# A change to a kernel

A Trainium2 kernel in raw Bass. Each change is traced through the code before it is run; then its result is given, and at the end why.

## The inputs

From the reference program:

~~~python
D_MODEL = 1024
BATCH = 1
SEQ = 2048
DEPTH = 1
DEC_BATCH = 1
DEC_SEQ = 256
PAST_LEN = 128
D_MIX = D_MODEL
D_HYENA = D_MIX // 2
HYENA_GROUPS = 8
HYENA_ORDER = 2
SHORT_CONV = 3
FILTER_BANDS = 16
FILTER_EMB = 1 + 2 * FILTER_BANDS
FILTER_HIDDEN = 64
N_DIR = 2
DECAY_MIN = -math.log(1e-2) / 1.5
DECAY_MAX = -math.log(1e-2) / 0.3
DECAY_SHIFT = 0.05
N_HEADS = 8
QK_NOPE = 64
QK_ROPE = 32
QK_HEAD = QK_NOPE + QK_ROPE
V_HEAD = 64
D_ATTN = N_HEADS * V_HEAD
Q_LORA = 256
KV_LORA = 128
ROPE_THETA = 10000.0
Q_BLOCK = 128
N_EXPERTS = 16
EC_CAPACITY = 2
D_EXPERT = 512
EPS = 1e-6
COL_HYENA = (HYENA_ORDER + 1) * D_HYENA
COL_Q = COL_HYENA + Q_LORA
COL_KV = COL_Q + KV_LORA
D_IN = COL_KV + QK_ROPE
kernel_name = "hymba_hyena_mla_ec_encoder"
~~~

The reference program's inputs, by name, type and shape:

~~~text
x_prompt: float32 [1, 2048, 1024]
x_sample: float32 [1, 256, 1024]
attn_norm: float32 [1, 1024]
w_in: float32 [1, 1024, 1952]
conv_w: float32 [1, 3, 1536]
conv_b: float32 [1, 1536]
filt_w1: float32 [1, 33, 64]
filt_b1: float32 [1, 64]
filt_w2: float32 [1, 64, 64]
filt_b2: float32 [1, 64]
filt_w3: float32 [1, 64, 2048]
filt_freq: float32 [1, 64]
filt_decay: float32 [1, 2, 2, 512]
hyena_bias: float32 [1, 2, 512]
q_a_norm: float32 [1, 256]
w_uq: float32 [1, 256, 768]
kv_a_norm: float32 [1, 128]
w_ukv: float32 [1, 128, 1024]
q_norm: float32 [1, 96]
k_norm: float32 [1, 96]
out_norm: float32 [1, 1024]
w_out: float32 [1, 1024, 1024]
mlp_norm: float32 [1, 1024]
w_router: float32 [1, 1024, 16]
w_gate: float32 [1, 16, 1024, 512]
w_up: float32 [1, 16, 1024, 512]
w_down: float32 [1, 16, 512, 1024]
~~~

## The kernel

This version passes the check below. Parts that the changes do not touch are left out, as marked.

~~~python
import math
from contextlib import ExitStack
import numpy as np
import concourse.bass as bass
from concourse import mybir
F32, F16, BF16 = mybir.dt.float32, mybir.dt.float16, mybir.dt.bfloat16
I32, U32 = mybir.dt.int32, mybir.dt.uint32
ALU = mybir.AluOpType
ACT = mybir.ActivationFunctionType
AX = mybir.AxisListType
P = 128
D = 1024
KD = D // P
GROUPS = (2048, 256)
T = sum(GROUPS)
NT = T // P
NTP = GROUPS[0] // P
DH = 512
CH = 3 * DH
QL, KVL, RD = 256, 128, 32
CM = QL + KVL + RD
NH, ND, QH, VH = 8, 64, 96, 64
E_N, FE = 16, 512
FEAT, FH = 33, 64
N2 = 64
EPS = 1e-6
CAPS = tuple(2 * n // E_N for n in GROUPS)
LG_GROUPS = 4
ROUNDS = 15
LG_ROWS = P // LG_GROUPS
LG_COLUMNS = (GROUPS[0] + 2 * GROUPS[1]) // LG_GROUPS
# ... lines 32 to 43 left out
    last = np.zeros((2, J // 2, N1, J, T1))
# ... lines 45 to 91 left out
    half = w * np.exp(-1j * np.pi * b / N1)
# ... lines 93 to 96 left out
        for at, sign in ((0, 1), (2, -1)):
            for m in range(2):
                out[at + m, j, 0, :, j], out[at + m, j, 1, :, j] = slots(w), slots(sign * other)
    for at, part in ((0, np.real), (2, np.imag)):
# ... lines 101 to 171 left out
TAKEN = []
def semaphores(nc, ctx, prefix):
    def sem(name):
        TAKEN.append(nc.alloc_semaphore(prefix + name))
        return TAKEN[-1]
# ... lines 177 to 188 left out
def copy_rows(eng, tile, ap, i, sem, store=False):
# ... lines 190 to 199 left out
def project(nc, io):
    W = T // 2
# ... lines 202 to 212 left out
    with ExitStack() as ctx:
        def sb(name, shape, dt=F32):
            return ctx.enter_context(nc.sbuf_tensor("pj_" + name, shape, dt))
        sem = semaphores(nc, ctx, "pj_")
        xT, xL = sb("xT", [P, KD, T], F16), sb("xL", [P, KD, T], F16)
# ... lines 218 to 227 left out
        eye = sb("eye", [P, P])
# ... lines 229 to 253 left out
        feats, arg, turns, h1, h2 = (view(R1, n * W, [2 * FEAT if n == 0 else P, W]) for n in range(5))
# ... lines 255 to 261 left out
        junk = squares[:, D + NH * VH:D + NH * VH + QL]
# ... lines 263 to 274 left out
        hT = [view(R2, 6656 + b * H2 * P, [QH, H2, P]) for b in range(2)]
        ps = ctx.enter_context(nc.psum_tensor("pj_ps", [P, 8, 512], F32))
# ... lines 277 to 279 left out
        pU = [ps[:, b, :] for b in range(2)]
# ... lines 281 to 284 left out
        pN = ps[:, 7, 3 * P:3 * P + 1]
# ... lines 286 to 297 left out
        x_turned, x_first, x_second = sem("x_turned"), sem("x_first"), sem("x_second")
# ... lines 299 to 318 left out
        def part_of(w, i):
            return w[:, i * KP:(i + 1) * KP, :]
        @block.sync
        def _(sp):
            copy_rows(sp, x[0], x_rows(0), 0, x_in[0])
            sp.dma_start(gainx, io["attn_norm"].to_broadcast([P, D])).then_inc(gain_in, 16)
            sp.dma_start(eye[:, :], io["tab_eye"]).then_inc(gain_in, 16)
# ... lines 326 to 445 left out
        def _(act):
# ... lines 447 to 451 left out
            def copy_xT(t):
                act.wait_ge(x_turned, t + 1)
                if t == 0:
                    act.wait_ge(x_sized, 3)
                for k in (slice(0, KD // 2), slice(KD // 2, KD)):
                    act.activation(xT[:, k, rows(t)], pX[t % 2][:, k, :], ACT.Copy, scale=x_scale[:, 0:1]).then_inc(x_first, 1)
            def copy_c(t):
# ... lines 459 to 461 left out
                act.activation(c[:, t, :], pC, ACT.Copy, scale=w_back["c"][:, 0:1]).then_inc(c_moved, 1)
# ... lines 463 to 473 left out
            def move_size(g):
                act.wait_ge(w_summed[g], 1)
                act.activation(w_each[g][:, :], pW[g], ACT.Copy, accum_out=w_size[g][:, 0:1]).then_inc(w_sized[g], 1)
# ... lines 477 to 482 left out
            def split_chunk(n):
# ... lines 484 to 487 left out
                act.activation(wH[n % 2][:, :, :], wch[:, :, :], ACT.Copy, scale=w_scale["u"][:, 0:1]).then_inc(wH_made, 1)
# ... lines 489 to 502 left out
            for i in range(C_PARTS):
                act.activation(part_of(wcH, i), part_of(wc, i), ACT.Copy, scale=w_scale["c"][:, 0:1]).then_inc(cH_made, 1)
# ... lines 505 to 549 left out
            def copy_cT(m):
# ... lines 551 to 553 left out
                act.activation(cT[m % 2][:, :, :], pT.rearrange("p (k t) -> p k t", k=3), ACT.Copy).then_inc(cT_ready, 1)
# ... lines 555 to 560 left out
            def move_k(m):
# ... lines 562 to 566 left out
                act.activation(v[m % 2], pK[:, :, ND:], ACT.Copy).then_inc(k_moved, 1)
# ... lines 568 to 574 left out
            def put(m, half):
                if half == 0 and m >= 2:
                    act.wait_ge(out_done[m % 2], 32 * (m // 2))
                for n in (2 * half, 2 * half + 1):
                    act.wait_ge(heads_turned, 4 * m + n + 1)
                    act.activation(hT[m % 2][:, 4 * n:4 * n + 4, :], pH[n % 2][0:QH, :, :], ACT.Copy).then_inc(hT_ready, 1)
                if half:
                    act.wait_ge(hT_ready, 4 * m + 4)
                    act.dma_start(io["QK"][:, :, rows(m)].rearrange("h d t -> d h t"), hT[m % 2]).then_inc(out_done[m % 2], 16)
# ... lines 584 to 621 left out
        def _(pe):
            def turn_x(t):
# ... lines 624 to 628 left out
                last.then_inc(x_turned, 1)
# ... lines 630 to 640 left out
            def add_squares(g, n):
                pe.wait_ge(w_squared[g], n)
                pe.matmul(pW[g], ones[:, :], w_sum[g][:, :], start=True, stop=True).then_inc(w_summed[g], 1)
# ... lines 644 to 656 left out
            for t in range(NT):
# ... lines 658 to 664 left out
                if t == 6:
                    pe.wait_ge(v_squared, 1)
                    pe.matmul(pN, ones[:, :], v_sq[:, :], start=True, stop=True).then_inc(v_summed, 1)
# ... lines 668 to 737 left out
        def _(dve):
            dve.memset(w1, 0.0).then_inc(cleared, 1)
            dve.memset(w2, 0.0).then_inc(cleared, 1)
            def norm(t):
# ... lines 742 to 744 left out
                if t >= 2:
                    dve.wait_ge(x_turned, t - 1)
# ... lines 747 to 752 left out
            def angles(n):
# ... lines 754 to 761 left out
                dve.tensor_scalar(turns, arg, 1 / (2 * math.pi), ROUND, ALU.mult, ALU.add).then_inc(f_chain, 1)
                dve.wait_ge(f_chain, at + 1)
                dve.tensor_scalar(turns, turns, ROUND, None, ALU.subtract).then_inc(f_chain, 1)
            def fold(n):
                at = F_STEPS * n + len(FCH) + 2
                for m, part in enumerate(TWO_PI):
                    dve.wait_ge(f_chain, at + m)
                    dve.scalar_tensor_tensor(arg, turns, -part, arg, ALU.mult, ALU.add).then_inc(f_chain, 1)
# ... lines 770 to 790 left out
            def bound_values():
                dve.wait_ge(v_summed, 1)
                dve.tensor_scalar(v_size[:, :], pN, KVL / V_MOST ** 2, 1e-30, ALU.mult, ALU.add).then_inc(v_sized, 1)
# ... lines 794 to 866 left out
            def add_squares(m):
                dve.wait_ge(heads_sq, m + 1)
                if m:
                    dve.wait_ge(with_eps2, 2 * m)
                for g in range(2):
                    heads = slice(NH * g, NH * g + NH)
                    dve.tensor_reduce(ss[:, heads], sq[:, heads, :], AX.X, ALU.add).then_inc(summed, 1)
            def norm_heads(m):
                xh = qk[m % 2]
                turn = xh[:, :, ND:]
# ... lines 877 to 888 left out
                dve.tensor_tensor(ra, turn, cos, ALU.mult).then_inc(chain, 1)
                dve.tensor_tensor(rb[:, :, 0:half], turn[:, :, half:], nsin, ALU.mult).then_inc(chain, 1)
                dve.tensor_tensor(rb[:, :, half:], turn[:, :, 0:half], sin, ALU.mult).then_inc(chain, 1)
                dve.wait_ge(chain, 7 * m + 7)
                dve.tensor_tensor(turn, ra, rb, ALU.add).then_inc(roped, 1)
# ... lines 894 to 924 left out
        at = (2 * d + order) * DH
        sp.dma_start(ahead["w3"][d * FH:(d + 1) * FH, :], io["filt_w3"][0, :, at:at + DH]).then_inc(landed, 16)
        sp.dma_start(ahead["decay"][:, d, :], io["filt_decay"][0, d, order:order + 1, :].to_broadcast([P, DH])).then_inc(landed, 16)
    for g, at in enumerate((0, NTP)):
# ... lines 929 to 937 left out
def attend(nc, io, z, ahead):
    L, LS = GROUPS
# ... lines 940 to 945 left out
    CW = 512
    NC = L // CW
# ... lines 948 to 970 left out
    with ExitStack() as ctx:
# ... lines 972 to 975 left out
        sem = semaphores(nc, ctx, "at_")
        eye = sb("eye", [P, P])
# ... lines 978 to 1044 left out
        def _(sp):
# ... lines 1046 to 1073 left out
            sp.dma_start(eye[:, :], io["tab_eye"]).then_inc(consts, 16)
# ... lines 1075 to 1157 left out
        def _(pe):
# ... lines 1159 to 1161 left out
            def slot(h, b, qb, j):
                if j == 0:
                    pe.wait_ge(split, SPLITS * h + pieces_until(("k", 0, qb if short(h) else NC - 1), ("q", 0, qb)))
# ... lines 1165 to 1177 left out
            def lead(h, b, qb, at):
                for j in slots_of(h, at):
                    slot(h, b, qb, j)
                if at == last_in(h):
                    pe.wait_ge(max_ready, NQ * h + qb + 1)
                    pe.transpose(pM[0][0:TQ, 0:P], mx[:, :], eye[:, :]).then_inc(max_turned, 1)
# ... lines 1184 to 1242 left out
        def _(dve):
# ... lines 1244 to 1257 left out
            def slot(h, qb, j):
# ... lines 1259 to 1266 left out
                dve.tensor_reduce(mxs[:, j // NC, j % NC:j % NC + 1], pM[j % 2][:, :], AX.X, ALU.max).then_inc(pM_free, 1)
# ... lines 1268 to 1375 left out
def first_stage(nc, io, s, order):
# ... lines 1377 to 1380 left out
    with ExitStack() as ctx:
# ... lines 1382 to 1385 left out
        sem = semaphores(nc, ctx, f"fs{order}_")
# ... lines 1387 to 1396 left out
        if closes:
            gin, zb, biased_y = sb("gin", [P, GB, 2, DH]), sb("zb", [P, DH]), sb("biased_y", [P, DH])
            pY = ps("pY")
# ... lines 1400 to 1475 left out
        def _(act):
# ... lines 1477 to 1490 left out
            def lag(i):
                b = i % 2
                if closes:
# ... lines 1494 to 1496 left out
                    act.activation(a[:, b, 0, :], pZ[:, 0, :], ACT.Copy).then_inc(z_moved, 1)
                if i >= 2:
                    act.wait_ge(a_out[b], 16 * (i // 2))
                for m in range(2):
                    act.wait_ge(a_made, 2 * i + m + 1)
                    act.activation(a[:, b, 2 + m, :], pA[m][:, i % AB, :], ACT.Copy).then_inc(a_moved, 1)
# ... lines 1503 to 1577 left out
        def _(dve):
# ... lines 1579 to 1584 left out
            def step(i):
# ... lines 1586 to 1593 left out
                if closes:
# ... lines 1595 to 1598 left out
                    dve.tensor_tensor(biased_y[:, :], pY[:, i % 2, :], zb[:, :], ALU.add).then_inc(closed, 1)
# ... lines 1600 to 1640 left out
def spectrum_products(nc, io, s, order):
# ... lines 1642 to 1648 left out
    with ExitStack() as ctx:
# ... lines 1650 to 1653 left out
        sem = semaphores(nc, ctx, f"sp{order}_")
# ... lines 1655 to 1661 left out
        xs = sb("xs", [P, 2, DH])
# ... lines 1663 to 1725 left out
        def _(act):
# ... lines 1727 to 1736 left out
            def move_x(n):
# ... lines 1738 to 1740 left out
                act.activation(xs[:, n % 2, :], pX[n % 2][:, :], ACT.Copy, scale=TAB_SCALE ** -2).then_inc(x_moved, 1)
            act.wait_ge(summed, 1)
            act.activation(each[:, 0:NT], pSum[:, 0:NT], ACT.Copy, accum_out=total[:, 0:1]).then_inc(totalled, 1)
            act.activation(each[:, NT:], pSum[:, NT:], ACT.Copy, accum_out=total[:, 1:2]).then_inc(totalled, 1)
# ... lines 1745 to 1841 left out
def merge(nc, io, s):
# ... lines 1843 to 1846 left out
    with ExitStack() as ctx:
# ... lines 1848 to 1851 left out
        sem = semaphores(nc, ctx, "mg_")
# ... lines 1853 to 1866 left out
        eye = sb("eye", [P, P])
# ... lines 1868 to 1871 left out
        junk = sb("junk", [P, D], BF16)
# ... lines 1873 to 1880 left out
        xT = s["hidden"][:, LG_COLUMNS:LG_COLUMNS + D].rearrange("p (k t) -> p k t", k=KD)
        pY, pX = ps("pY", [P, KD, P]), ps("pX", [P, KD, P])
        pU, pL, pV = ps("pU", [P, D]), ps("pL", [P, LG_ROWS]), ps("pV", [P, DH])
        eye_in, mgain_in, wr_cleared, wr_in = sem("eye_in"), sem("mgain_in"), sem("wr_cleared"), sem("wr_in")
# ... lines 1885 to 1896 left out
        x_turned, xT_ready, routed, lg_ready = sem("x_turned"), sem("xT_ready"), sem("routed"), sem("lg_ready")
# ... lines 1898 to 1911 left out
        def _(sp):
# ... lines 1913 to 1921 left out
            sp.dma_start(eye[:, :], io["tab_eye"]).then_inc(eye_in, 16)
# ... lines 1923 to 2009 left out
        def _(act):
# ... lines 2011 to 2029 left out
            def copy_xT(t):
                act.wait_ge(x_turned, t + 1)
                if t:
                    act.wait_ge(routed, t)
                for h in range(2):
                    act.activation(xT[:, 4 * h:4 * h + 4, :], pX[:, 4 * h:4 * h + 4, :], ACT.Copy).then_inc(xT_ready, 1)
            def copy_logits(t):
# ... lines 2037 to 2045 left out
                act.activation(to, of, ACT.Copy, scale=x_back[:, 0:1]).then_inc(lg_ready, 1)
            def high_x(t):
# ... lines 2048 to 2050 left out
                act.activation(parts[t % 2][:, 0, :], xn[:, t % 2, :], ACT.Copy).then_inc(x_high, 1)
# ... lines 2052 to 2055 left out
            def square_x(t):
# ... lines 2057 to 2065 left out
                act.activation(junk[:, :], x2[:, b, :], ACT.Square, scale=D ** -0.5, accum_out=mx[:, b:b + 1]).then_inc(x_squared, 1)
            def high_w(i):
# ... lines 2068 to 2070 left out
                act.activation(wH[i], places[i], ACT.Copy, scale=scaled_gain[:, i // 2:i // 2 + 1]).then_inc(wH_made, 1)
            act.wait_ge(w_summed, 1)
            act.activation(w_each[:, :], pW, ACT.Copy, scale=MOST ** -2, accum_out=w_size[:, 0:1]).then_inc(w_sized, 1)
# ... lines 2074 to 2108 left out
        def _(pe):
# ... lines 2110 to 2124 left out
            def turn_x(t):
# ... lines 2126 to 2132 left out
                last.then_inc(x_turned, 1)
# ... lines 2134 to 2161 left out
            pe.wait_ge(eye_in, 16)
# ... lines 2163 to 2179 left out
        def _(dve):
# ... lines 2181 to 2199 left out
            def add(t):
# ... lines 2201 to 2205 left out
                for h in range(2):
                    dve.scalar_tensor_tensor(x2[:, b, h * 512:(h + 1) * 512], pU[:, h * 512:(h + 1) * 512], w_back[:, 0:1],
                                             x[:, b, h * 512:(h + 1) * 512], ALU.mult, ALU.add).then_inc(added, 1)
            def norm_x(t):
                b = t % 2
                dve.wait_ge(root_x, t + 1)
                if t >= 2:
                    dve.wait_ge(x_turned, t - 1)
# ... lines 2214 to 2221 left out
            def leave_y(t):
                for h in range(2):
                    k = slice(4 * h, 4 * h + 4)
                    dve.wait_ge(yT_ready, 2 * t + h + 1)
                    dve.scalar_tensor_tensor(yL[t % 2][:, k, :], pY[:, k, :], Y_SCALE, yT[t % 2][:, k, :],
# ... lines 2227 to 2257 left out
SLOT_TILES = ((0, 0, P), (0, P, P), (1, 0, CAPS[1]))
NTOK = sum(n for _, _, n in SLOT_TILES)
PARTS = P // CAPS[1]
DOWN_ORDER = (0, 2, 1)
W_PARTS = 4
D_PARTS = 2
def moe(nc, io):
    with ExitStack() as ctx:
        def sb(name, dt=F32):
            return ctx.enter_context(nc.sbuf_tensor("mo_" + name, [P, len(SLOT_TILES), E_N], dt))
        chosen = {"gather": sb("gather", I32), "scatter": sb("scatter", I32)}
        sem = semaphores(nc, ctx, "mo_")
        weights = {"raw": ctx.enter_context(nc.sbuf_tensor("mo_raw", [P, 2, KD, FE], F32)),
                   "sums": ctx.enter_context(nc.sbuf_tensor("mo_sums", [P, W_PARTS], F32)),
                   "ones": ctx.enter_context(nc.sbuf_tensor("mo_ones", [P, P], F32)),
                   "tiny": ctx.enter_context(nc.sbuf_tensor("mo_tiny", [P, 2], F32)),
                   "size": ctx.enter_context(nc.sbuf_tensor("mo_size", [P, 4 + W_PARTS], F32)),
                   "x_scale": ctx.enter_context(nc.sbuf_tensor("mo_x_scale", [P, 1], F32))}
        for name, shape, dt in (("hi", [P, 2, KD, FE], F16), ("lo", [P, 2, KD, FE], F16), ("scale", [P, 1], F32)):
            weights[name] = [ctx.enter_context(nc.sbuf_tensor(f"mo_{name}{b}", shape, dt)) for b in range(2)]
        weights["down"] = ctx.enter_context(nc.sbuf_tensor("mo_down", [P, FE // P, D], F32))
        weights["down_in"] = [sem(f"down_in{i}") for i in range(D_PARTS)]
        weights["raw_in"] = [sem(f"raw_in{i}") for i in range(W_PARTS)]
# ... lines 2281 to 2284 left out
def load_gate_up(eng, io, weights, e, i):
    rows = slice(i % 2 * D // 2, (i % 2 + 1) * D // 2)
    in_ = io[("w_gate", "w_up")[i // 2]][0, e, rows, :]
    eng.dma_start(part_of(weights["raw"], i), in_.rearrange("(k p) f -> p k f", p=P)).then_inc(weights["raw_in"][i], 16)
def part_of(w, i):
    g, half = divmod(i, 2)
    return w[:, g, half * KD // 2:(half + 1) * KD // 2, :]
def square_part(act, weights, e, i, junk):
    act.wait_ge(weights["raw_in"][i], 16 * e + 16)
    if i == 0 and not (isinstance(e, int) and e == 0):
        act.wait_ge(weights["summed"], e)
    act.activation(junk, part_of(weights["raw"], i), ACT.Square, scale=1 / MOST,
                   accum_out=weights["sums"][:, i:i + 1]).then_inc(weights["squared"], 1)
def add_squares(pe, weights, out, e):
    pe.wait_ge(weights["squared"], W_PARTS * e + W_PARTS)
    if not (isinstance(e, int) and e == 0):
        pe.wait_ge(weights["sized"], e)
    pe.matmul(out, weights["ones"][:, :], weights["sums"][:, :], start=True, stop=True).then_inc(weights["summed"], 1)
def move_size(act, weights, total, e):
    act.wait_ge(weights["summed"], e + 1)
    if not (isinstance(e, int) and e == 0):
        act.wait_ge(weights["floored"], e)
    act.activation(weights["size"][:, 4:], total, ACT.Copy, accum_out=weights["size"][:, 0:1]).then_inc(weights["sized"], 1)
def find_scale(pool, weights, e, b):
    size, tiny = weights["size"], weights["tiny"]
    pool.wait_ge(weights["sized"], e + 1)
    if not (isinstance(e, int) and e == 0):
        pool.wait_ge(weights["powered"], e)
    pool.tensor_tensor(size[:, 1:2], size[:, 0:1], tiny[:, 0:1], ALU.add).then_inc(weights["floored"], 1)
    pool.wait_ge(weights["floored"], e + 1)
    if not early(e):
        pool.wait_ge(weights["lo_made"], W_PARTS * (e - 1))
    pool.tensor_tensor(weights["scale"][b][:, :], size[:, 1:2], tiny[:, 1:2], ALU.pow).then_inc(weights["powered"], 1)
def make_hi(act, weights, e, b, i):
    if i == 0:
        act.wait_ge(weights["powered"], e + 1)
        act.wait_ge(weights["squared"], W_PARTS * e + W_PARTS)
    act.activation(part_of(weights["hi"][b], i), part_of(weights["raw"], i), ACT.Copy, scale=weights["scale"][b][:, 0:1]
                   ).then_inc(weights["hi_made"], 1)
def make_lo(eng, weights, e, b, i):
    eng.wait_ge(weights["hi_made"], W_PARTS * e + i + 1)
    eng.scalar_tensor_tensor(part_of(weights["lo"][b], i), part_of(weights["raw"], i), weights["scale"][b][:, 0:1],
                             part_of(weights["hi"][b], i), ALU.mult, ALU.subtract).then_inc(weights["lo_made"], 1)
# ... lines 2328 to 2333 left out
def choose(nc, io, chosen, weights):
    NC, NJ = len(SLOT_TILES), NTP // 4 + 1
# ... lines 2336 to 2339 left out
    assert LG_GROUPS == 4 and GROUPS == (NP * P, NS * H) and CAPS == (2 * P, P // PARTS) and E_N == 16
    with ExitStack() as ctx:
# ... lines 2342 to 2345 left out
        sem = semaphores(nc, ctx, "ch_")
        eye = sb("eye", [P, P])
# ... lines 2348 to 2353 left out
        upto, sooner = (order[:, :].bitcast(F16)[:, n * P:(n + 1) * P] for n in range(2))
        same16 = sb("same16", [P, 8], F16)
        ones, eights = sb("ones", [P, P], F16), sb("eights", [P, P], F16)
        keep = [sb(f"keep{b}", [P, 2, 4, E_N], I32) for b in range(2)]
        cand = sb("cand", [P, 2, 3, E_N], I32)
        mask, mask_s = sb("mask", [P, NP, 3, E_N], F16), sb("mask_s", [P, NS, 3, E_N], F16)
        over, tied = sb("over", [P, NP + NS, E_N], F16), sb("tied", [P, NP + NS, E_N], F16)
        allowed, taken = sb("allowed", [P, NP + NS, E_N], F16), sb("taken", [P, NP + NS, E_N], F16)
        nothing = sb("nothing", [P, 2, E_N], F16)
        over_sum, tied_sum, taken_sum = sb("over_sum", [P, 2, E_N], F16), sb("tied_sum", [P, 4, E_N], F16), sb("taken_sum", [P, 4, E_N], F16)
        slot, slot_a, slot_b = (sb(n, [P, NP + NS, E_N], I32) for n in ("slot", "slot_a", "slot_b"))
        at_a, at_b = (sb(n, [P, NP + NS, E_N], F16) for n in ("at_a", "at_b"))
        in_a, in_b = (sb(n, [P, NP + NS, 2, 16, 8], F16) for n in ("in_a", "in_b"))
        own, listed = sb("own", [P, 2, 2, 16, 8]), sb("listed", [P, 2, 2, 16])
        spread = sb("spread", [P, NC, 2, 8, 16], F16)
        token = sb("token", [P, NC, E_N])
        pT = ps("pT", [P, 8, 4, LG_ROWS])[:, 8 - NJ:, :, :]
        logits = pT[:, :, :, 0:E_N]
        pN = ps("pN", [P, 512])
        pC = ps("pC", [P, 512])[:, 0:2 * 3 * E_N].rearrange("p (g j e) -> p g j e", g=2, j=3)
        pP = ps("pP", [P, 512])
        before, before_s = pP[:, 0:NP * E_N].rearrange("p (t e) -> p t e", e=E_N), pP[0:H, NP * E_N:(NP + NS) * E_N].rearrange("p (t e) -> p t e", e=E_N)
        pO = [ps(f"pO{g}", [P, 512])[:, 0:2 * P].rearrange("p (s b e) -> p s b e", s=2, b=16) for g in range(2)]
        pF = ps("pF", [P, 512])[:, 0:NC * E_N].rearrange("p (c e) -> p c e", c=NC)
# ... lines 2378 to 2388 left out
        def _(sp):
            sp.dma_start(eye[:, :], io["tab_eye"]).then_inc(loaded, 16)
# ... lines 2391 to 2395 left out
            for i in range(W_PARTS):
# ... lines 2397 to 2405 left out
            for i in range(W_PARTS):
# ... lines 2407 to 2411 left out
        def _(pool):
            pool.memset(ones[:, :], 1.0).then_inc(ones_made, 1)
            pool.memset(eights[:, :], float(CAPS[0] // CAPS[1])).then_inc(ones_made, 1)
            pool.memset(slot[:, :, :], 0).then_inc(ones_made, 1)
            pool.memset(nothing[:, :, :], 0.0).then_inc(ones_made, 1)
            pool.memset(weights["ones"][:, :], 1.0).then_inc(consts, 1)
            pool.wait_ge(consts, 1)
            pool.memset(weights["tiny"][:, 0:1], 1e-30).then_inc(consts, 1)
            pool.wait_ge(consts, 2)
# ... lines 2421 to 2427 stand in the diff
            pe.transpose(pT[:, 0, :, :].rearrange("p q e -> p (q e)"), lg[:, GROUPS[0] // LG_GROUPS:], eye[:, :])
            for n in range(4):
                last = pe.transpose(pT[:, 1:NJ, n, :], lg[:, n * P:(n + 1) * P], eye[:, :])
            last.then_inc(turned, 1)
# ... lines 2432 to 2464 left out
            for n in range(ROUNDS):
                count(n)
                if n == ROUNDS // 4:
                    add_squares(pe, weights, pN[:, 0:W_PARTS], 0)
# ... lines 2469 to 2480 left out
            last.then_inc(spotted, 1)
            pe.wait_ge(spread_made, 1)
            for c in range(NC):
                for g in range(2):
# ... lines 2485 to 2491 stand in the diff
            act.activation(ex[:, :, :, :], ex[:, :, :, :], ACT.Exp).then_inc(exps, 1)
            for i in range(W_PARTS):
                square_part(act, weights, 0, i, part_of(weights["hi"][0], i))
            move_size(act, weights, pN[:, 0:W_PARTS], 0)
            for i in range(W_PARTS):
                make_hi(act, weights, 0, 0, i)
            square_part(act, weights, 1, 0, part_of(weights["hi"][1], 0))
            act.wait_ge(tabs_in, 48)
            act.wait_ge(in_b_made, 1)
            for t in range(NP + NS):
# ... lines 2502 to 2510 stand in the diff
                ins.then_inc(sem, 1)
                dve.wait_ge(sem, n)
            over_experts = lambda x: x.unsqueeze(3).to_broadcast([P, NJ, 4, E_N])
# ... lines 2514 to 2524 left out
            def low_piece(n):
                i, k = divmod(n, 4)
                raw, hi, lo = (part_of(w, i)[:, k, :] for w in (weights["raw"], weights["hi"][0], weights["lo"][0]))
                dve.wait_ge(weights["hi_made"], i + 1)
                made = dve.scalar_tensor_tensor(lo, raw, weights["scale"][0][:, 0:1], hi, ALU.mult, ALU.subtract)
                if k == 3:
                    made.then_inc(weights["lo_made"], 1)
            def narrow(n):
# ... lines 2533 to 2549 left out
                dve.scalar_tensor_tensor(as_float(now[:, :, 1:, :]), pC, float(CAPS[0]), as_float(cand[:, :, :, :]), ALU.is_ge, ALU.mult
# ... lines 2551 to 2575 left out
            for p, t, of, g in lines:
                dve.scalar_tensor_tensor(allowed[p, t, :], (before, before_s)[g], float(CAPS[g]), tied[p, t, :], ALU.is_le, ALU.mult
# ... lines 2578 to 2583 left out
            for n in range(LOW_ROUNDS + 4, 4 * W_PARTS):
# ... lines 2585 to 2611 left out
            for c in range(NC):
# ... lines 2613 to 2621 left out
def experts(nc, io, chosen, weights):
    NC = len(SLOT_TILES)
    FT = FE // P
    starts = [sum(n for _, _, n in SLOT_TILES[:c]) for c in range(NC)]
    with ExitStack() as ctx:
# ... lines 2627 to 2630 left out
        sem = semaphores(nc, ctx, "ex_")
        hi, lo, wd = weights["hi"], weights["lo"], weights["down"]
        x_scale, scale, tiny = weights["x_scale"], weights["scale"], weights["tiny"]
        now_g = [sb(f"now_g{b}", [P, NC], I32) for b in range(2)]
        shares = [sb(f"shares{b}", [P, NC, E_N]) for b in range(2)]
        gates = [sb(f"gates{b}", [P, NC]) for b in range(2)]
        now_s = [sb(f"now_s{b}", [P, NC], I32) for b in range(2)]
        now_w = [sb(f"now_w{b}", [P, NC]) for b in range(2)]
        xs = [[sb(f"xs{b}{c}", [P, D]) for c in range(2)] for b in range(2)]
        x_both = [sb(f"x_both{b}", [P, 2 * KD, NTOK], F16) for b in range(2)]
        xT, xL = ([x[:, m * KD:(m + 1) * KD, :] for x in x_both] for m in range(2))
        both, back = sb("both", [P, 1]), [sb(f"back{b}", [P, 1]) for b in range(2)]
        si = sb("si", [P, 2, NTOK])
        hT = sb("hT", [P, FT, NTOK])
        hH, hL = sb("hH", [P, FT, NTOK], F16), sb("hL", [P, FT, NTOK], F16)
        wdH, wdL = sb("wdH", [P, FT, D], F16), sb("wdL", [P, FT, D], F16)
        junk, h_junk = sb("junk", [P, KD // 2 * FE], BF16), sb("h_junk", [P, NTOK], BF16)
        h_sums, h_size, h_scale = sb("h_sums", [P, FT]), sb("h_size", [P, 2 + FT]), sb("h_scale", [P, 1])
        d_sums, d_size, d_scale = sb("d_sums", [P, D_PARTS]), sb("d_size", [P, 2 + D_PARTS]), sb("d_scale", [P, 1])
        y_both, y_back = sb("y_both", [P, 1]), sb("y_back", [P, 1])
        ys = [[sb(f"ys{b}{c}", [P, D]) for c in range(NC)] for b in range(2)]
        for b in range(2):
            xs[b].append(ys[b][2][2 * CAPS[1]:3 * CAPS[1], :])
# ... lines 2654 to 2659 stand in the diff
        part = ys[0][2][CAPS[1]:2 * CAPS[1], 0:512]
        ticks = sem("ticks")
        listed_g, placed, gated = sem("listed_g"), sem("placed"), sem("gated")
        shared = [sem(f"shared{b}") for b in range(2)]
        gathered = [sem(f"gathered{b}") for b in range(2)]
        multiplied, backed = sem("multiplied"), sem("backed")
        x_turned, gate_made, up_made = [sem(f"x_turned{b}") for b in range(2)], sem("gate_made"), sem("up_made")
# ... lines 2667 to 2670 left out
            sem("d_squared"), sem("d_summed"), sem("d_sized"), sem("d_floored"), sem("d_powered"))
        hH_made, hL_made, dH_made, dL_made = sem("hH_made"), sem("hL_made"), sem("dH_made"), sem("dL_made")
        y_multiplied, y_backed = sem("y_multiplied"), sem("y_backed")
        scattered, halved = sem("scattered"), sem("halved")
# ... lines 2675 to 2680 stand in the diff
            with eng.Fori(1, E_N // 2 - 1) as i:
                step(2 * i, 0, 2)
                step(2 * i + 1, 1, 2)
            step(E_N - 2, 0, 1)
            step(E_N - 1, 1, 0)
# ... lines 2686 to 2692 stand in the diff
                    sp.dma_start_transpose(x_both[b][:, :, starts[c]:starts[c] + n], xs[b][c][0:n, :].bitcast(F16)
                                           ).then_inc(x_turned[b], 16)
            def step(e, b, more):
                if more:
                    turn(e + 1, 1 - b)
                if more == 2:
                    for i in range(W_PARTS):
                        sp.wait_ge(weights["lo_made"], W_PARTS * e + W_PARTS + i + 1)
                        load_gate_up(sp, io, weights, e + 2, i)
                if more:
# ... lines 2703 to 2709 stand in the diff
        def _(pool):
            pool.memset(mark[:, :], 0.0).then_inc(ticks, 1)
            pool.wait_ge(ticks, 1)
            def tick(n):
                pool.wait_ge(ticks, n + 1)
                pool.tensor_tensor(mark[:, 1:2], mark[:, 0:1], mark[:, 0:1], ALU.add).then_inc(ticks, 1)
# ... lines 2716 to 2728 stand in the diff
                                            ).then_inc(shared[b], 16)
            def scatter(e, b, left):
                if not begins(e):
                    pool.wait_ge(scattered, 16 * NC * e)
                for i, c in enumerate(DOWN_ORDER):
                    g, _, n = SLOT_TILES[c]
                    pool.wait_ge(y_ready, 2 * NC * e + 2 * i + 2)
                    tick((NC + 1) * (e + 1) - left + i)
# ... lines 2737 to 2739 left out
            def scale_h(e):
# ... lines 2741 to 2743 left out
                if not begins(e):
                    pool.wait_ge(y_backed, e)
                pool.tensor_tensor(h_scale[:, :], h_size[:, 1:2], tiny[:, 1:2], ALU.pow).then_inc(h_powered, 1)
            def scale_d(e):
# ... lines 2748 to 2750 left out
                if not begins(e):
                    pool.wait_ge(y_backed, e)
                pool.tensor_tensor(d_scale[:, :], d_size[:, 1:2], tiny[:, 1:2], ALU.pow).then_inc(d_powered, 1)
            def step(e, b, more):
                if not begins(e):
# ... lines 2756 to 2758 left out
                if not begins(e):
                    scatter(e - 1, 1 - b, 2 - more)
                scale_d(e)
# ... lines 2762 to 2767 stand in the diff
            scatter(E_N - 1, 1, 3)
            pool.wait_ge(scattered, 16 * NC * E_N)
        @block.scalar
        def _(act):
            def gate(e, b, f):
# ... lines 2773 to 2775 left out
                if not (begins(e) and f < 2):
                    act.wait_ge(h_ready, FT * e + f - 1)
                act.activation(si[:, f % 2, :], pG[f % 2][:, 0:NTOK], ACT.Silu, scale=back[b][:, 0:1]).then_inc(silued, 1)
            def square_h(e, f):
                act.wait_ge(h_ready, FT * e + f + 1)
                if f == 0 and not begins(e):
# ... lines 2782 to 2784 left out
                act.activation(h_junk[:, :], hT[:, f, :], ACT.Square, scale=1 / MOST, accum_out=h_sums[:, f:f + 1]
                               ).then_inc(h_squared, 1)
            def move_h(e):
                act.wait_ge(h_summed, e + 1)
                if not begins(e):
                    act.wait_ge(h_floored, e)
                act.activation(h_size[:, 2:], pH, ACT.Copy, accum_out=h_size[:, 0:1]).then_inc(h_sized, 1)
            def high_h(e):
                act.wait_ge(h_powered, e + 1)
                if not begins(e):
                    act.wait_ge(y_made, 2 * NC * e)
                act.activation(hH[:, :, :], hT[:, :, :], ACT.Copy, scale=h_scale[:, 0:1]).then_inc(hH_made, 1)
            def square_d(e, i, more):
                act.wait_ge(weights["down_in"][i], 16 * e + 16)
                if i == 0 and not begins(e):
                    act.wait_ge(d_summed, e)
                    if more:
                        act.wait_ge(weights["squared"], W_PARTS * e + 2 * W_PARTS)
                if i or not (begins(e) or more):
                    act.wait_ge(d_squared, D_PARTS * e + i)
                act.activation(junk[:, :].rearrange("p (k f) -> p k f", f=D), down_part(wd, i), ACT.Square, scale=1 / MOST,
                               accum_out=d_sums[:, i:i + 1]).then_inc(d_squared, 1)
            def move_d(e):
                act.wait_ge(d_summed, e + 1)
                if not begins(e):
                    act.wait_ge(d_floored, e)
                act.activation(d_size[:, 2:], pD, ACT.Copy, accum_out=d_size[:, 0:1]).then_inc(d_sized, 1)
            def square_w(e, i):
                if i == 0:
                    act.wait_ge(d_squared, D_PARTS * e - D_PARTS)
                else:
                    act.wait_ge(weights["squared"], W_PARTS * e + i)
                square_part(act, weights, e, i, junk[:, :].rearrange("p (k f) -> p k f", f=FE))
            def high_w(e, b, i):
                if i % 2 == 0 and not (isinstance(e, int) and e == 1):
                    act.wait_ge((gate_made, up_made)[i // 2], FT * (e - 1))
                make_hi(act, weights, e, b, i)
            def step(e, b, more):
                if more:
                    high_w(e + 1, 1 - b, 0)
                if not begins(e):
# ... lines 2826 to 2831 left out
                if not begins(e):
# ... lines 2833 to 2847 left out
                gate(e, b, 2)
                if more == 2:
                    square_w(e + 2, 3)
                square_h(e, 2)
# ... lines 2852 to 2857 stand in the diff
            high_h(E_N - 1)
        @block.tensor
        def _(pe):
            def product(e, b, f, g, more=0):
                out, done, free = ((pG, gate_made, silued), (pU, up_made, h_ready))[g]
                if not (begins(e) and f < 2):
                    pe.wait_ge(free, FT * e + f - 1)
                if f == 1 and g and not begins(e):
                    pe.wait_ge(y_ready, 2 * NC * (e - 1) + 4)
                if f == 0 and not g and not begins(e) and more:
                    pe.wait_ge(weights["sized"], e + 2)
                if f == 1 and not g and not begins(e):
# ... lines 2870 to 2872 left out
                if f == 0:
                    pe.wait_ge(weights["lo_made"], W_PARTS * e + 2 * g + 2)
                for k in range(KD):
                    for w, x in ((hi, xT), (hi, xL), (lo, xT)):
                        last = pe.matmul(out[f % 2][:, 0:NTOK], w[b][:, g, k, f * P:(f + 1) * P], x[b][:, k, :],
                                         start=(k == 0 and w is hi and x is xT), stop=(k == KD - 1 and w is lo))
                last.then_inc(done, 1)
            def add_h(e):
                pe.wait_ge(h_squared, FT * e + FT)
                if not begins(e):
                    pe.wait_ge(h_sized, e)
                pe.matmul(pH, weights["ones"][:, :], h_sums[:, :], start=True, stop=True).then_inc(h_summed, 1)
            def add_d(e):
                pe.wait_ge(d_squared, D_PARTS * e + D_PARTS)
                if not begins(e):
                    pe.wait_ge(d_sized, e)
                pe.matmul(pD, weights["ones"][:, :], d_sums[:, :], start=True, stop=True).then_inc(d_summed, 1)
            def down(e):
# ... lines 2891 to 2893 left out
                def of_prompt(c):
                    n = SLOT_TILES[c][2]
                    for half in range(2):
                        if not begins(e):
                            pe.wait_ge(y_ready, 2 * NC * (e - 1) + 4 * c + 1 + half)
                        for f in range(FT):
                            for m, (h, w) in enumerate(pairs):
                                last = pe.matmul(pY[c][0:n, half * 512:(half + 1) * 512], h[:, f, starts[c]:starts[c] + n],
# ... lines 2902 to 2905 left out
                at, n = starts[2], CAPS[1]
                for r in range(2):
                    for m, (h, w) in enumerate(pairs):
                        for j in range(4):
                            f, half = 2 * (j // 2) + r, j % 2
                            last = pe.matmul(pU[1][n * j:n * j + n, :], h[:, f, at:at + n],
                                             w[:, f, half * 512:(half + 1) * 512], start=(r == 0 and m == 0),
                                             stop=(r == 1 and m == 2))
                            if r and m == 2 and j >= 2:
# ... lines 2915 to 2921 stand in the diff
                product(e, b, 0, 1)
                product(e, b, 1, 0)
                if not begins(e):
                    down(e - 1)
                add_d(e)
                product(e, b, 1, 1)
                product(e, b, 2, 0)
                product(e, b, 2, 1)
                if more == 2:
# ... lines 2931 to 2936 stand in the diff
        @block.vector
        def _(dve):
            def place_gather(e, b):
                dve.tensor_copy(now_g[b][:, :], chosen["gather"][:, :, bass.ds(e, 1)].rearrange("p c e -> p (c e)")
                                ).then_inc(listed_g, 1)
            def keep_gates(e, b):
# ... lines 2943 to 2946 left out
                dve.tensor_copy(gates[b][0:CAPS[1], 2:3], shares[b][0:CAPS[1], 2, bass.ds(e, 1)]).then_inc(gated, 1)
            def place(e, b):
# ... lines 2949 to 2951 left out
                if not early(e):
                    dve.wait_ge(scattered, 16 * NC * (e - 1))
# ... lines 2954 to 2958 left out
                dve.tensor_scalar(now_w[b][0:CAPS[1], 2:3], gates[b][0:CAPS[1], 2:3], y_back[0:CAPS[1], 0:1], None,
                                  ALU.mult).then_inc(placed, 1)
            def find_back(e, b):
                dve.wait_ge(weights["powered"], e + 1)
                if not begins(e):
# ... lines 2964 to 2969 left out
            def close(e, b, f):
                dve.wait_ge(silued, FT * e + f + 1)
                dve.wait_ge(up_made, FT * e + f + 1)
                if f == 0 and not begins(e):
                    dve.wait_ge(hL_made, e)
                dve.scalar_tensor_tensor(hT[:, f, :], pU[f % 2][:, 0:NTOK], back[b][:, 0:1], si[:, f % 2, :],
                                         ALU.mult, ALU.mult).then_inc(h_ready, 1)
            def low_h(e):
                dve.wait_ge(hH_made, e + 1)
                dve.scalar_tensor_tensor(hL[:, :, :], hT[:, :, :], h_scale[:, 0:1], hH[:, :, :], ALU.mult, ALU.subtract
                                         ).then_inc(hL_made, 1)
            def high_d(e, i):
                if i == 0:
                    dve.wait_ge(d_powered, e + 1)
                    if not begins(e):
                        dve.wait_ge(y_made, 2 * NC * e)
# ... lines 2986 to 2990 left out
            def leave_sample(e, b):
                n = SLOT_TILES[2][2]
                for h in range(2):
                    half = slice(h * 512, (h + 1) * 512)
                    dve.wait_ge(y_made, 2 * NC * e + h + 3)
                    dve.wait_ge(y_ready, 2 * NC * e + h + 2)
                    dve.tensor_scalar(part[0:n, :], pU[1][n * h:n * h + n, :], now_w[b][0:n, 2:3], None, ALU.mult
                                      ).then_inc(halved, 1)
                    dve.wait_ge(halved, 2 * e + h + 1)
                    dve.scalar_tensor_tensor(ys[b][2][0:n, half], pU[1][n * (2 + h):n * (2 + h) + n, :],
                                             now_w[b][0:n, 2:3], part[0:n, :], ALU.mult, ALU.add).then_inc(y_ready, 1)
            def leave(e, b, c, h):
                n, half = SLOT_TILES[c][2], slice(h * 512, (h + 1) * 512)
                dve.wait_ge(y_made, 2 * NC * e + 4 * c + h + 1)
                dve.tensor_scalar(ys[b][c][0:n, half], pY[c][0:n, half], now_w[b][0:n, c:c + 1], None, ALU.mult
                                  ).then_inc(y_ready, 1)
            def step(e, b, more):
                last, other = e - 1, 1 - b
                goes = not begins(e)
# ... lines 3010 to 3036 left out
                low_d(e, 0)
                close(e, b, 2)
                low_d(e, 1)
# ... lines 3040 to 3046 stand in the diff
            dve.wait_ge(placed, 2 * E_N)
            for h in range(2):
                leave(E_N - 1, 1, 0, h)
# ... lines 3050 to 3085 left out
def build(nc, io, phases=PHASES):
# ... lines 3087 to 3095 left out
    io = {name: nc.dram_tensor("in_" + name, laid_shape(name), F32, kind="ExternalInput").ap() for name in INPUTS}
    for name, a in tables().items():
        arrays[name] = a
        io[name] = nc.dram_tensor(name, a.shape, F32, kind="ExternalInput").ap()
    for name, shape in SCRATCH.items():
        io[name] = nc.dram_tensor("s_" + name, shape, F32, kind="Internal").ap()
    for name, L in (("y_prompt", GROUPS[0]), ("y_sample", GROUPS[1])):
        io[name] = nc.dram_tensor(name, (1, L, D), F32, kind="ExternalOutput").ap()
# ... lines 3104 to 3106 left out
~~~

## The check

Each version is built for the chip and then run in the instruction-level simulator with its race detector on. The run must end, and the outputs must be finite and agree with the reference within bounds. A version can fail by a data race, a semaphore race, a deadlock, NaN or inf, wrong values, a read of memory that it has not written, or a refusal by the build. The simulator fills memory that was never written with NaN and refuses most reads of bytes that still belong to an earlier tile.

## Change 1, to the kernel above

~~~diff
--- before.py
+++ after.py
@@ -2421,7 +2421,6 @@
             pool.memset(weights["tiny"][:, 1:2], -0.5).then_inc(consts, 1)
             pool.wait_ge(consts, 3)
             find_scale(pool, weights, 0, 0)
-            find_scale(pool, weights, 1, 1)
         @block.tensor
         def _(pe):
             pe.wait_ge(loaded, 32)
@@ -2485,7 +2484,6 @@
                     last = pe.matmul(pF[:, c, 8 * g:8 * g + 8], spread[:, c, g, :, :].rearrange("p a b -> p (a b)"), same16[:, :],
                                      start=True, stop=True)
             last.then_inc(found, 1)
-            add_squares(pe, weights, pN[:, 0:W_PARTS], 1)
         @block.scalar
         def _(act):
             act.wait_ge(chain, 2)
@@ -2502,9 +2500,6 @@
                 n = P if t < NP else H
                 spots = in_b[0:n, t, :, :, :].rearrange("p g b e -> p (g b e)")
                 act.activation(spots, spots, ACT.Copy, scale=ids[0:n, t:t + 1]).then_inc(numbered, 1)
-            for i in range(1, W_PARTS):
-                square_part(act, weights, 1, i, part_of(weights["hi"][1], i))
-            move_size(act, weights, pN[:, 0:W_PARTS], 1)
         @block.vector
         def _(dve):
             def step(ins, sem, n):
@@ -2654,6 +2649,11 @@
         pG = [ps(f"pG{r}", [P, 512]) for r in range(2)]
         pU = [ps(f"pU{r}", [P, 512]) for r in range(2)]
         pY = [ps(f"pY{c}", [P, D]) for c in range(2)]
+        first_turned = [pY[c][:, :].bitcast(F16).rearrange("p (k t) -> p k t", t=P) for c in range(2)]
+        first_turned.append(pU[1][:, :].bitcast(F16)[:, 0:2 * KD * CAPS[1]].rearrange("p (k t) -> p k t", t=CAPS[1]))
+        eye, eye16 = hT[:, 0, 0:P], junk[:, 0:P].bitcast(F16)
+        eye_in, eye_made, first_made = sem("eye_in"), sem("eye_made"), [sem(f"first_made{c}") for c in range(NC)]
+        first_in, first_high, first_low = [sem(f"first_in{c}") for c in range(NC)], sem("first_high"), sem("first_low")
         pN = pG[0][:, NTOK:NTOK + W_PARTS]
         pH, pD = (pG[1][:, at:at + n] for at, n in ((NTOK, FT), (NTOK + 4, D_PARTS)))
         mark = sb("mark", [P, 2])
@@ -2675,6 +2675,8 @@
         block = ctx.enter_context(nc.Block())
         def begins(e):
             return isinstance(e, int) and e == 0
+        def turns(e, b):
+            return 24 * e + 24 * b
         def over_experts(eng, step):
             step(0, 0, 2)
             step(1, 1, 2)
@@ -2686,7 +2688,7 @@
         @block.sync
         def _(sp):
             def turn(e, b):
-                sp.wait_ge(gathered[b], 24 * e - 24 * b + 48)
+                sp.wait_ge(gathered[b], turns(e, b))
                 if e >= 2:
                     sp.wait_ge(up_made, FT * (e - 1))
                 for c, (_, _, n) in enumerate(SLOT_TILES):
@@ -2703,7 +2705,7 @@
                     for i in range(D_PARTS):
                         sp.wait_ge(dL_made, D_PARTS * e + i + 1)
                         load_down(sp, io, weights, e + 1, i)
-            turn(0, 0)
+            sp.dma_start(eye, io["tab_eye"]).then_inc(eye_in, 16)
             for e in range(E_N):
                 step(e, e % 2, 2 if e < E_N - 2 else E_N - 1 - e)
         @block.gpsimd
@@ -2716,13 +2718,17 @@
             def gather(e, b):
                 pool.wait_ge(listed_g, e + 1)
                 if not early(e):
-                    pool.wait_ge(x_turned[b], 24 * e - 24 * b)
+                    if isinstance(e, int) and e == 2:
+                        for made in first_made:
+                            pool.wait_ge(made, 1)
+                    else:
+                        pool.wait_ge(x_turned[b], turns(e - 2, b))
                     pool.wait_ge(gated, e - 1)
                 tick(e if isinstance(e, int) and e < 3 else (NC + 1) * e - 9)
                 for c, (_, _, n) in enumerate(SLOT_TILES):
                     pool.indirect_dma_start(out=xs[b][c][0:n, :], out_offset=None, in_=io["XN"],
                                             in_offset=bass.IndirectOffsetOnAxis(ap=now_g[b][0:n, c:c + 1], axis=0)
-                                            ).then_inc(gathered[b], 16)
+                                            ).then_inc(first_in[c] if begins(e) else gathered[b], 16)
                 for c, (_, _, n) in enumerate(SLOT_TILES):
                     pool.indirect_dma_start(out=shares[b][0:n, c, :], out_offset=None, in_=io["AF"],
                                             in_offset=bass.IndirectOffsetOnAxis(ap=now_g[b][0:n, c:c + 1], axis=0)
@@ -2762,6 +2768,7 @@
                 if more == 2:
                     find_scale(pool, weights, e + 2, b)
             gather(0, 0)
+            find_scale(pool, weights, 1, 1)
             gather(1, 1)
             over_experts(pool, step)
             scale_h(E_N - 1)
@@ -2852,6 +2859,12 @@
                 if more == 2:
                     move_size(act, weights, pN, e + 2)
                 gate(e, b, 3)
+            for i in range(1, W_PARTS):
+                square_part(act, weights, 1, i, part_of(weights["hi"][1], i))
+            move_size(act, weights, pN, 1)
+            for c, (_, _, n) in enumerate(SLOT_TILES):
+                act.wait_ge(first_made[c], 1)
+                act.activation(xT[0][:, :, starts[c]:starts[c] + n], first_turned[c][:, 0:KD, :], ACT.Copy).then_inc(first_high, 1)
             over_experts(act, step)
             square_h(E_N - 1, 3)
             move_h(E_N - 1)
@@ -2915,7 +2928,11 @@
                                 last.then_inc(y_made, 1)
                 of_prompt(1)
             def step(e, b, more):
-                pe.wait_ge(x_turned[b], 24 * e - 24 * b + 48)
+                if begins(e):
+                    pe.wait_ge(first_high, NC)
+                    pe.wait_ge(first_low, NC)
+                else:
+                    pe.wait_ge(x_turned[b], turns(e, b))
                 product(e, b, 0, 0, more)
                 if not begins(e):
                     add_h(e - 1)
@@ -2931,6 +2948,15 @@
                     add_squares(pe, weights, pN, e + 2)
                 product(e, b, 3, 0)
                 product(e, b, 3, 1)
+            pe.wait_ge(eye_made, 1)
+            for c, (_, _, n) in enumerate(SLOT_TILES):
+                at = 2 * CAPS[1] if c == 2 else 0
+                pe.wait_ge(first_in[c], 16)
+                for k in range(2 * KD):
+                    last = pe.transpose(first_turned[c][:, k, :], xs[0][c][0:n, :].bitcast(F16)[:, k * P:(k + 1) * P], eye16[at:at + n, at:at + n])
+                last.then_inc(first_made[c], 1)
+                if c == 0:
+                    add_squares(pe, weights, pN, 1)
             over_experts(pe, step)
             add_h(E_N - 1)
             down(E_N - 1)
@@ -3040,7 +3066,12 @@
                 close(e, b, 3)
             place_gather(0, 0)
             place_gather(1, 1)
+            dve.wait_ge(eye_in, 16)
+            dve.tensor_copy(eye16, eye).then_inc(eye_made, 1)
             find_back(0, 0)
+            for c, (_, _, n) in enumerate(SLOT_TILES):
+                dve.wait_ge(first_made[c], 1)
+                dve.tensor_copy(xL[0][:, :, starts[c]:starts[c] + n], first_turned[c][:, KD:, :]).then_inc(first_low, 1)
             over_experts(dve, step)
             low_h(E_N - 1)
             place(E_N - 1, 1)
~~~

### Trace

1. Hunks in order.
- H1, choose/pool: drops `find_scale(pool, weights, 1, 1)` (sized, powered, floored).
- H2, choose/pe: drops `add_squares(..., 1)` (squared, sized, summed, choose's pN).
- H3, choose/act: drops `square_part` of expert 1, parts 1 to 3, and `move_size(..., 1)`.
- H4, experts: new `first_turned` (f16 views of pY[0], pY[1], pU[1]), `eye` in hT, `eye16` in junk, and semaphores eye_in, eye_made, first_made[c], first_in[c], first_high, first_low.
- H5: `turns(e, b) = 24e + 24b`.
- H6, sp `turn`: the wait on gathered[b] uses `turns`.
- H7, sp: `turn(0, 0)` is replaced by a DMA into `eye`.
- H8, pool `gather`: new waits; expert 0's row gathers increment first_in[c].
- H9, pool: `find_scale(..., 1, 1)` between the first two gathers.
- H10, act: moved squares and `move_size`, then copies of `first_turned[c][:, 0:KD, :]` into xT[0].
- H11, pe `step`: expert 0 waits on first_high and first_low.
- H12, pe: 3 x 16 transposes, with `add_squares(pN, 1)` after c = 0.
- H13, dve: copy of eye into eye16, then copies of `first_turned[c][:, KD:, :]` into xL[0].

2. Counts of gathered and x_turned. Each gather or turn adds 3 x 16 = 48. Slot 0 now receives nothing from expert 0, so its total after expert e is 48(e/2) = 24e: 48 at e = 2, 192 at e = 8, 336 at e = 14. Slot 1 after odd e holds 48(e+1)/2 = 24e + 24: 48 at e = 1, 384 at e = 15. `turns` gives exactly these. Pool waits on `turns(e - 2, b)`: 48 at e = 3 (turn 1), 48 at e = 4 (turn 2), 336 at e = 15 (turn 13). All match.

3. The e == 2 branch of `gather`. Is e a Python int there? `over_experts` calls `step(0, 0, 2)` and `step(1, 1, 2)` with ints, and the existing `tick(e if isinstance(e, int) and e < 3 ...)` treats e = 2 as an int. The call of `gather` inside `step` is left out. Gather 2 rewrites xs[0], whose readers are now the PE transposes; it waits for every first_made[c] >= 1, which the last transpose of each tile raises on completion. Matmuls complete in program order, so the overwrite follows the reads.

4. Shapes and banks of first_turned. pY[c] is [128, 1024] fp32, 4096 bytes per partition, two banks of 2048. As f16 it has 2048 elements, viewed [128, 16, 128]; each k takes 256 bytes. So k 0 to 7 fill the first bank and k 8 to 15 the second. pU[1] is [128, 512] fp32, 2048 bytes, one bank. CAPS[1] = 2 x 256 / 16 = 32, so 2 x 8 x 32 = 512 f16 elements, viewed [128, 16, 32], 64 bytes per k. Here k 0 to 7 are bytes 0 to 511 and k 8 to 15 are bytes 512 to 1023, both in the same bank, on all 128 partitions.

5. Legality of the transposes. Input f16, identity f16, output f16; runs are of even length on 4-byte boundaries. For c = 2, xs[0][2] is `ys[0][2][64:96]`, and `at = 64` gives `eye16[64:96, 64:96]`, an identity block starting on the same partition. Do c = 2 (row tile at 64) and the full-height transposes share a bank? No: c = 2 writes pU[1] alone, and `add_squares` writes pN in pG[0]. The PSUM reads at f16 are element-aligned.

6. Readers of first_turned. ScalarE: `act.wait_ge(first_made[c], 1)` then `act.activation(xT[0][...], first_turned[c][:, 0:KD, :], ACT.Copy)`. VectorE: `dve.wait_ge(first_made[c], 1)` then `dve.tensor_copy(xL[0][...], first_turned[c][:, KD:, :])`. Both wait for the TensorE writes. For c = 0 and c = 1 step 4 puts the two reads in different banks, so they may overlap. For c = 2 both read the single bank of pU[1]. Does anything order them? ScalarE before its copy waits on raw_in, summed, floored and first_made; VectorE waits on eye_in, powered (plus lines left out in `find_back`, issued before any copy) and first_made. first_high and first_low are waited on only by TensorE in the printed lines; neither loop waits on the other's semaphore. Both c = 2 copies are released by the same increment of first_made[2]. The Trainium skill, "PSUM — Partial Sum Buffer", states that two different engines on one bank and quadrant at once raise a collision error, a ScalarE read against a VectorE read included, even at disjoint columns. This is an unordered PSUM bank conflict.

7. eye and eye16. The DMA writes `hT[:, 0, 0:P]`; VectorE reads it after eye_in >= 16. The next writer of hT[:, 0] is `close(0, 0, 0)`, after up_made >= 1, which follows the transposes, which follow eye_made. eye16 is read by TensorE after eye_made >= 1. The next writers of junk are `square_d` and `square_w` in ScalarE's steps. Are the transposes done by then? ScalarE has already waited on first_made[0], [1] and [2] in its prelude, so the identity is no longer needed. The moved squares write into `hi[1]`, not junk.

8. Moved scale chain for expert 1. squared stands at 5 after choose; parts 1 to 3 bring it to 8. `add_squares` waits squared >= 8 and sized >= 1, and raises summed to 2. `move_size` waits summed >= 2 and floored >= 1, and raises sized to 2. `find_scale` waits sized >= 2, powered >= 1, and raises floored and powered to 2. Is there a cycle? TensorE needs first_in[0], from gather(0, 0), issued before Pool blocks; ScalarE's squares need only raw_in[i] >= 32, from loads in choose. gather(1, 1) is merely delayed. The chain resolves. pN shares a bank with pG[0]; `product(0, 0, 0, 0)` follows first_high >= 3, which ScalarE raises after `move_size` in its strict FIFO, and summed >= 2 precedes that read.

9. Later writers. pU[1] is next written by `product(0, 0, 1, 1)` and pY by `down(0)`, both after first_high >= 3 and first_low >= 3, each with `start` on its first matmul. x_both[0] is rewritten by `turn(2, 0)` after up_made >= 4, as before. Dropping `turn(0, 0)` removes its wait on gathered[0], replaced by first_in[c]. `make_hi(1)` waits powered >= 2 and squared >= 8 before overwriting hi[1].

10. Weighing. Counts, shapes, identity lifetime and the scale chain hold, so no deadlock or refusal is foreseen. The one open fault is step 6: two engines read the one bank of pU[1] with no semaphore between them, an absence of order that holds on every schedule. The forecast is failure by a data race, as a PSUM bank conflict at the c = 2 copies.

Verdict before the run: it fails with a data race (chance of passing: 22 in 100).

### Result

The version failed with a data race.

~~~text
PsumBankConflict: PSUM bank conflict (core 0): Activation READ(ex_pU1) and the earlier DVE READ(ex_pU1) both use PSUM bank 3, partitions 0-31, and nothing orders them: the earlier instruction is DVE instruction #2263 and engine Activation is only synchronized with DVE instructions through #2258.
Prior Instruction I-32906 : DVE TensorCopy wait:S[ex_first_made2]>=1 out=[dt.float16@ex_x_both0_set+2560:[[4608, 128], [288, 8], [1, 32]]] in=[dt.float16@ex_pU1_set+256:[[1024, 128], [1, 256]]]  update:S[ex_first_low]++1
Current Instruction I-30546 : ACT Activation wait:S[ex_first_made2]>=1 out=[dt.float16@ex_x_both0_set+256:[[4608, 128], [288, 8], [1, 32]]] in=[dt.float16@ex_pU1_set:[[1024, 128], [1, 256]], 0, 1, 0] func=ActivationFunctionType.Copy  update:S[ex_first_high]++1
~~~

## Trying a fix

Step 6 found this: after `S[ex_first_made2]>=1`, DVE TensorCopy I-32906 and Activation I-30546 both read `ex_pU1`, bank 3, unordered. A repair must order them. VectorE waiting on `first_high` suits because ScalarE's prelude is fully printed; the other tiles split by bank.

~~~diff
--- before.py
+++ after.py
@@ -3072,4 +3072,6 @@
             for c, (_, _, n) in enumerate(SLOT_TILES):
                 dve.wait_ge(first_made[c], 1)
+                if c == 2:
+                    dve.wait_ge(first_high, NC)
                 dve.tensor_copy(xL[0][:, :, starts[c]:starts[c] + n], first_turned[c][:, KD:, :]).then_inc(first_low, 1)
             over_experts(dve, step)
~~~

ScalarE raises `first_high` to 3 when its read of `pU[1]` completes, so VectorE's read follows it. The new wait closes no cycle: ScalarE's prelude needs the scale chain and `first_made`, never `first_low`, and VectorE raises `eye_made` beforehand. No later increment disturbs the count of 3. The remaining risk is a second fault in the expert loop that this conflict hid; the other counts traced hold. Chance of passing: 85 in 100.

The patched version passed the check.

The run confirms that one wait orders the third tile's two copies, and that no other fault shows in the simulator; the patched version was not run on a chip. The patch cures the fault; as it waits for all of ScalarE's copies, it also puts ScalarE's first two copies before VectorE's third. It gives up the overlap of the third tile's two reads, while the first two tiles keep theirs. The try's "A repair must order them" is too strong: with the two halves of the third tile in separate banks, the two reads would need no order. ScalarE waiting on `first_low` before its third copy would be another place; it was not run, and it would rest on the left-out lines of `find_back`.

## Why change 1 failed

The deciding rule is in the Trainium skill, "PSUM — Partial Sum Buffer": two engines on one bank and quadrant collide, read against read included. The same page says a chip raises an error and colliding readers mostly get wrong data, so a chip is harmed when the copies overlap (not run). Before the change, `turn(0, 0)` filled `x_both[0]` by DMA transposes out of SBUF, with no PSUM read at all.

The trace in hindsight. The forecast was right. Step 6 decided it, using the byte layout of step 4. Step 3 took e = 2 in `gather` to be an int although the call is left out. Step 6 noted left-out lines in `find_back`, and the message settles that they do not order the two copies. Step 8 assumed expert 1's weight loads are issued in choose, in lines left out. Step 9 took the `start` of the first matmul into `pY` as given, though that argument is in lines left out. The patched version leaves those parts alone and passes, so they hold in the simulator; this settles nothing about the chip.

To carry over. When one PSUM result is split between ScalarE and VectorE for evacuation, work out the bank of each part in bytes for every tile size, the small last tile included. Accesses of two different engines to PSUM, two reads included, need separate banks, separate quadrants or an order between them.
